# A change to a kernel

A Trainium2 kernel in raw Bass. Each change is traced through the code before it is run; then its result is given, and at the end why.

## The inputs

From the reference program:

~~~python
D_MODEL = 1024
BATCH = 1
SEQ = 512
DEPTH = 1
HEAD_DIM = 64
N_HEADS_A = 4
N_HEADS_C = 4
N_HEADS_D = 4
CONV_CH = 4 * HEAD_DIM
CONV_K = 3
MIX_WIDTH = (N_HEADS_A + N_HEADS_C + N_HEADS_D) * HEAD_DIM + CONV_CH
N_GROUPS = MIX_WIDTH // HEAD_DIM
BLOCK = 128
CMP_LEN = 32
CMP_STRIDE = 16
CMP_HIDDEN = 256
SEL_BLOCK = 64
N_SELECT = 16
NSA_WINDOW = 512
N_NSA_BRANCH = 3
DILATED_CONFIGS = ((128, 1), (512, 4), (2048, 16))
D_FF = -(-(8 * D_MODEL) // (3 * 256)) * 256
A_COLS = N_HEADS_A * HEAD_DIM + 6 * HEAD_DIM + N_NSA_BRANCH * N_HEADS_A
IN_COLS = A_COLS + 3 * CONV_CH + 3 * N_HEADS_C * HEAD_DIM + 3 * N_HEADS_D * HEAD_DIM
NEG_INF = -1e30
FORCE_SCORE = 1e6
RMS_EPS = 1e-6
DEPTH_2 = 4
N_MIXERS = 4
N_A = (DEPTH_2 + 3) // 4
N_B = (DEPTH_2 + 2) // 4
N_C = (DEPTH_2 + 1) // 4
N_D = DEPTH_2 // 4
A_HEADS = 4
A_DV = D_MODEL // A_HEADS
A_DK = A_DV // 2
A_CHUNK = 64
A_IN = 2 * A_HEADS * A_DK + 2 * A_HEADS * A_DV + 2 * A_HEADS
B_HEAD_DIM = 64
B_WINDOW = 128
def setup_inputs(seed=0):
    out = dict(first_inputs(seed))
    for name, value in second_inputs(seed + 1).items():
        if name != "x":
            out[name + "_2"] = value
    return out
def setup_inputs(seed=0):
    import zlib
    import numpy as np
    out = dict(_drawn_inputs(seed))
    spreads = {}
    factors = {'g_q_nsa': 8.0,
     'g_k_cmp': 8.0,
     'g_k_slc': 8.0,
     'g_k_win': 8.0,
     'pe_k_cmp': 6.171,
     'g_q_dil': 8.0,
     'g_k_dil': 6.82,
     'g_out': 3.294,
     'g_ffn': 4.542,
     'ada_b_2': 5.364,
     'mlstm_norm_2': 64.0,
     'swa_sinks_2': 8.0,
     'hgrn_lower_bounds_2': 5.836,
     'hgrn_norm_2': 8.0,
     'diff_norm_2': 31.824}
    for name, (base, spread) in spreads.items():
        noise = np.random.default_rng([zlib.crc32(name.encode()), seed]).standard_normal(out[name].shape)
        drawn = base * np.exp(spread * noise) if base else spread * noise
        out[name] = jnp.asarray(drawn.astype(out[name].dtype))
    for name, factor in factors.items():
        out[name] = (out[name] * factor).astype(out[name].dtype)
    return out
~~~

## The kernel

This version passes the check below. Parts that the changes do not touch are left out, as marked.

~~~python
from collections import namedtuple
from contextlib import ExitStack, contextmanager
import numpy as np
import concourse.bass as bass
import concourse.mybir as mybir
F32 = mybir.dt.float32
F32R = mybir.dt.float32r
I32 = mybir.dt.int32
ACT = mybir.ActivationFunctionType
ALU = mybir.AluOpType
AX_X = mybir.AxisListType.X
P = 128
S = 512
D = 1024
DT = D // P
HD = 64
# ... lines 17 to 24 left out
CMP_LEN, CMP_STRIDE = 32, 16
# ... lines 26 to 65 left out
    for step in HG_STEPS:
# ... lines 67 to 101 left out
def constants():
# ... lines 103 to 109 left out
    mult = (dist <= 128).astype(int) + (dist % 4 == 0) + (dist % 16 == 0)
# ... lines 111 to 127 left out
    inv = np.zeros((P, 1), np.float32)
    for b in (0, HD):
        for j in range(16):
            inv[b + j, 0] = np.float32(-1.0 if j < 8 else 1.0) * np.float32(ROPE_THETA) ** np.float32(-(j % 8) * 2.0 / 16)
    band = (P + p) - np.arange(2 * P)[None, :]
    for at in (2, 4):
        layer[at, :, 128:129] = inv
# ... lines 135 to 164 left out
def wait(eng, semaphore, value):
    if not isinstance(value, int) or value > 0:
        eng.wait_ge(semaphore, value)
# ... lines 168 to 171 left out
        n += len(tiles) + len(values) + n_gates(part) + (8 if part == "first" else 0) + DT + 2 * FT + 3 * DT
    return n
def program(nc, xT, wstream, ada, cond, cols, kept, bigc, layerc, pos, yT, parts):
    slots_total = stream_length(parts)
    ctx = ExitStack()
    with ctx:
        base = 16512
        top = [0]
        def place(name, shape, dt, at=None):
            size = int(np.prod(shape[1:]))
            if at is None:
# ... lines 183 to 220 left out
        AT = {}
        for name, at, more in (("first", s1, h_at + 5 * S), ("late", big + 13312, big + 13312 + 3104)):
            whole = place(f"att_p_{name}", [P, 4, 520], F32, at)
            p0 = 0 if name == "first" else 260
            AT[name] = dict(
                s=[whole[:, r, 0:520 - p0] for r in range(4)], p=[whole[:, r, p0:520] for r in range(4)],
                sink=[whole[:, e:4:2, 2 * P:2 * P + 1] for e in range(2)],
                pt=[place(f"att_pt_{name}{r}", [P, S], F32, (at + 2080, at + 2592, more)[r]) for r in range(3)],
                tok=[place(f"att_tok_{name}{r}", [P, P], F32, more + S + r * P) for r in range(2)])
# ... lines 230 to 251 left out
        key_rows = place("key_rows", [P, 2, 2, S], F32, ada_at)
# ... lines 253 to 271 left out
        bank = [ctx.enter_context(nc.psum_tensor(f"bank{b}", [P, S], F32)) for b in range(8)]
# ... lines 273 to 291 left out
        att_sum = ln_small[:, 1:4, :].rearrange("p a t -> p (a t)")
# ... lines 293 to 317 left out
        lb_w = small[:, 16:80]
        names = ["const_loaded", "layer_const_loaded", "pos_loaded", "hi_done", "lo_done", "slot_used", "lin_free", "value_done",
                 "ada_used", "ada_mod", "cond_loaded", "cond_done", "sil_done", "part_hi", "part_lo", "n_sq", "n_sum",
                 "n_root", "n_inv", "n_spread", "h_ready", "ln_part", "ln_pivot", "ln_centred", "ln_squared", "ln_added", "ln_residual", "ln_sum", "ln_moment",
                 "ln_var_done", "ln_root", "ln_inv", "ln_spread", "ln_times", "ln_y", "ln_x",
                 "x_scaled", "g_sq", "g_sum", "g_root", "g_inv", "g_spread", "g_out", "att_scores", "att_ready",
                 "att_exp", "att_normed", "att_turned", "att_copied", "att_pv", "att_token", "att_side", "att_out", "rms_turned", "gate_split", "ml_gw_split", "gate_in", "gate_kept_raw", "gate_turned", "gate_pre",
                 "gate_out", "blk_ready", "blk_hi_done", "blk_lo_done", "cmp_raw", "cmp_turned", "cmp_hidden", "cmp_act", "cmp_mm", "cmp_sq",
                 "cmp_root", "v_turned", "v_out", "conv_step", "dil_ready", "mix_ready", "st_scores", "st_abs", "st_log", "st_keep",
                 "st_suffix", "st_arg", "st_attn", "st_pv", "st_out", "rope_ready", "rope_turned", "rope_out",
                 "rope_ang", "ml_gate", "ml_pre", "ml_log", "ml_rows", "ml_turn", "ml_w", "ml_ms", "ml_dd", "g_kept", "g_wide",
                 "ml_spread", "ml_diag", "ml_exp", "ml_a", "ml_den", "ml_num", "ml_out", "ml_sig",
                 "hg_lb", "hg_lbe", "hg_sig", "hg_ready", "hg_late", "hg_early", "hg_mm", "hg_put", "hg_wide", "hg_diag", "hg_unpacked",
                 "hg_pv", "hg_out", "gate_kept", "swa_zero", "df_moved", "df_keys", "df_ms", "lam_in", "lam_exp", "stored", "act_chain", "dve_chain"]
        sm = namedtuple("Semaphores", names)(*[ctx.enter_context(nc.semaphore(name)) for name in names])
        raw_loaded = [ctx.enter_context(nc.semaphore(f"raw_loaded{r}")) for r in range(RING)]
        ada_loaded = [ctx.enter_context(nc.semaphore(f"ada_loaded{r}")) for r in range(ADA_RING)]
        def half(tile_index, head):
            return proj[HD * (head % 2):HD * (head % 2) + HD, tile_index, :]
        def job(q, k, width, bias_ap, values, sink=None, off=0, new_sink=False):
            return dict(q=q, k=k, w=width, bias=bias_ap, v=values, sink=sink, off=off, new_sink=new_sink)
        def unit(jobs, dest, gate=None, half=None):
            return dict(jobs=jobs, dest=dest, gate=gate, half=half, last=half != 0)
        def pair_tiles(heads):
            return [(pair, i) for pair in range(heads // 2) for i in range(TT)]
        def nsa_units():
            units = []
            for pair, i in [(pair, TT - 1 - i) for pair, i in pair_tiles(NSA_HEADS)]:
                both, w = proj[:, pair, i * P:(i + 1) * P], (i + 1) * P
                for e in range(2):
                    hd, b = 2 * pair + e, HD * e
                    tok = bias[:, hd, S - w:S]
# ... lines 350 to 356 stand in the diff
        def dil_units():
            units = []
            for pair, i in pair_tiles(4):
                both, w = proj[:, 6 + pair, i * P:(i + 1) * P], (i + 1) * P
                units.append(unit([job(both, dil_keys[:, e, pair, 0:w], w, dil_bias[:, 2 * pair + e, S - w:S],
                                       [(first_v[:, j, 256 + (2 * pair + e) * HD:256 + (2 * pair + e + 1) * HD], P)
                                        for j in range(i + 1)]) for e in range(2)], both))
            return units
        def swa_units():
            units = []
            for pair, i in pair_tiles(16):
                kv, lo = pair // 4, max(0, i - 1)
                both, w = proj[:, pair, i * P:(i + 1) * P], (i + 1 - lo) * P
                units.append(unit([job(both[HD * e:HD * e + HD, :], swa_k[HD * e:HD * e + HD, e, kv, lo * P:(i + 1) * P],
                                       w, lc[:, 512 - w:512],
                                       [(swa_v[:, j, kv, :], P) for j in range(lo, i + 1)],
                                       sink=neg_sinks[:, 2 * pair + e:2 * pair + e + 1], new_sink=i == 0, off=2 * P - w)
# ... lines 374 to 380 stand in the diff
        def df_keys_of(hd, c):
            return df_k[:, hd, :] if c else proj[:, 8 + hd, :]
        def item(src, mat, scale, gain, out, mul=None):
            return dict(src=src, mat=mat, scale=scale, gain=gain, out=out, mul=mul)
        two_halves = block64[:, HD - 1:HD + 1]
        one = ones[:, 0:1]
        def norm_sums(kind, a, b):
            per = NORM_COLS[kind]
            if kind == "in":
                g = a // 4
                return bank[6 + g][:, per * (a - 4 * g):per * (b - 4 * g)]
            if kind == 2:
                return bank[6 + a % 2][:, 0:S:P]
            if kind == 0:
                return ml_cells[:, 4 * TT + per * a:4 * TT + per * b, 0]
            return bank[NORM_SUMS[kind]][:, per * a:per * b]
        def norm_columns(kind, a, b):
            return inv_rms[:, NORM_COLS[kind] * a:NORM_COLS[kind] * b]
        def widened(it):
            return it["mat"].shape == two_halves.shape
        def norm_group(kind, items, q):
            return (NORM_EARLY[kind], len(items)) if q else (0, NORM_EARLY[kind])
        def squares_at(kind, at, t):
            return sq[max(t - 1, 0) % 2] if kind == 2 else (rt if kind in (0, 3) else sq)[at % 2]
        def first_norms():
            items = []
            for t, g in ((0, "g_q_nsa"), (1, "g_q_nsa"), (6, "g_q_dil"), (7, "g_q_dil"), (17, "g_k_dil"),
                         (18, "g_k_dil")):
                items.append(item([proj[:, t, :]], two_halves, 1.0, [col(g)], [[proj[:, t, :]]]))
            for kind, (t, g) in enumerate(((9, "g_k_slc"), (10, "g_k_win"))):
                items.append(item([proj[0:HD, t, :]], block64[0:HD, 0:2], 1.0, [col(g)[0:HD, :]],
                                  [[key_rows[HD:P, 1, kind, :], key_rows[0:HD, 0, kind, :]]]))
# ... lines 413 to 427 left out
        def mod_col(layer, sub, kind, j, n=1):
# ... lines 429 to 581 left out
                inputs = len(tiles) + len(values) + n_gates(part) + (8 if part == "first" else 0)
# ... lines 583 to 627 left out
        def _(pe):
# ... lines 629 to 639 left out
            def m_tile(k, mt, i, step, mt_step, hi, lo, chunks, parts_from=None):
# ... lines 641 to 643 left out
                for s, m in enumerate(chunks):
                    if parts_from is not None:
# ... lines 646 to 672 left out
            def value_slot(k, mt, s, i=0, step=0, between=lambda t: None):
                pe.wait_ge(sm.lo_done, k + 1 + step * i)
                hi, lo = (w[k % RING][:, :, :].rearrange("p (c t) m -> p c (t m)", c=2) for w in (w_hi, w_lo))
                for t in range(TT):
                    if s == 0:
                        pe.wait_ge(sm.lin_free, mt + t - 3 + step * i)
                    out, tok = bank[(mt + t) % 4][:, :], slice(t * P, (t + 1) * P)
                    for c in range(2):
                        d = 2 * s + c
                        mm(out, h_hi[:, d, tok], hi[:, c, :], start=d == 0, stop=False)
                        mm(out, h_hi[:, d, tok], lo[:, c, :], start=False, stop=False)
                        op = mm(out, h_lo[:, d, tok], hi[:, c, :], start=False, stop=d == DT - 1)
# ... lines 685 to 689 left out
            def value_tile(k, mt):
# ... lines 691 to 693 left out
                for t in range(TT):
                    out, tok = bank[mt % 4][:, t * P:(t + 1) * P], slice(t * P, (t + 1) * P)
                    for c in range(DT):
                        mm(out, h_hi[:, c, tok], w_hi[r][:, c, :], start=c == 0, stop=False)
                        mm(out, h_hi[:, c, tok], w_lo[r][:, c, :], start=False, stop=False)
                        op = mm(out, h_lo[:, c, tok], w_hi[r][:, c, :], start=False, stop=c == DT - 1)
# ... lines 700 to 713 left out
            def early_chunk(c):
                k, mt = n["slot"], n["mt"]
                pe.wait_ge(sm.part_hi, n["part"] + c + 1)
                for q in range(EARLY):
                    if c == 0:
                        wait(pe, sm.lin_free, mt + q - 3)
# ... lines 720 to 845 left out
            def out_spread(part, items, t):
                wait(pe, sm.g_out, n["gn"] + t - 1 if t >= 2 else 0)
# ... lines 848 to 860 left out
                        c += 1
                    if few and t == 1:
                        out_spread(part, items, t + 2)
                n.add(gn=len(items), gq=2)
                early_done()
            def attention(units, bufs, side=(6, 7), tail=False, between=lambda step: None, dense=0, banks=(0, 1)):
                a, g, u0, steps = n["att"], n["att_g"], n["unit"], steps_of(units)
                for step in range(len(steps) + 7):
                    both = len(banks) == 3
                    if step < len(steps) and not (both and step % 2):
                        wait(pe, sm.att_ready, a + step - 1)
                        for s in range(step, step + 1 + both):
                            it = units[steps[s][0]]["jobs"][steps[s][1]]
                            mm(bank[banks[s % len(banks)]][:, 0:it["w"]], it["q"], it["k"], start=True,
                               stop=True).then_inc(sm.att_scores, 1)
                    if 2 <= step <= len(steps) + 1:
                        j = step - 2
                        u, c = steps[j]
                        it = units[u]["jobs"][c]
                        if j < dense:
                            idle_products(6, 1, 384 if j == 0 else P)
                        pe.wait_ge(sm.att_exp, a + j + 1)
                        wait(pe, sm.att_copied, a + j - 1)
                        at = it["off"]
                        for t, (_, keys) in enumerate(it["v"]):
                            op = turn(bank[2 + j % 2][0:keys, t * P:(t + 1) * P], bufs["p"][j % 4][:, at:at + keys],
                                      ident)
                            at += keys
                        op.then_inc(sm.att_turned, 1)
                    if 4 <= step <= len(steps) + 3:
                        j = step - 4
                        u, c = steps[j]
# ... lines 893 to 901 stand in the diff
                        pe.wait_ge(sm.att_token, u0 + steps[step - 6][0] + 1)
                        wait(pe, sm.att_out, g - len(side) + 1)
                        turn(bank[side[g % len(side)]][:, 0:P], bufs["tok"][g % 2][:, :], ident).then_inc(sm.att_side, 1)
                        g += 1
                    between(step)
                    if tail and step > len(steps):
                        idle_products(0, 1)
                n.add(att=len(steps), unit=len(units), att_g=sum(it["last"] for it in units))
            def diff_attention():
                a, g, items = n["att"], n["att_g"], out_norms(3)
                for step in range(len(DF_UNITS) + 3):
                    if step < len(DF_UNITS):
                        hd, i = DF_UNITS[step]
                        w = (i + 1) * P
                        for c in range(2):
                            wait(pe, sm.att_ready, a + 2 * step + c - 2 if 2 * step + c >= 3 else 0)
                            if i + c == 0:
                                pe.wait_ge(sm.df_keys, hd + 1)
                            mm(bank[1 + (2 * step + c) % 3][:, 0:w], proj[:, hd, i * P:(i + 1) * P],
                               df_keys_of(hd, c)[:, 0:w], start=True, stop=True).then_inc(sm.att_scores, 1)
                    if 2 <= step <= len(DF_UNITS) + 1:
                        u = step - 2
                        pe.wait_ge(sm.att_normed, u + 1)
                        wait(pe, sm.att_copied, a + u - 1 if u >= 2 else 0)
                        for t in range(DF_UNITS[u][1] + 1):
                            op = turn(bank[4 + u % 2][:, t * P:(t + 1) * P], df_p[u % 3][:, 0, t * P:(t + 1) * P], ident)
                        op.then_inc(sm.att_turned, 1)
                    if step >= 3:
                        u = step - 3
                        hd, i = DF_UNITS[u]
                        pe.wait_ge(sm.att_copied, a + u + 1)
                        wait(pe, sm.att_out, g + u - 1 if u >= 2 else 0)
                        if step == len(DF_UNITS) + 2:
# ... lines 935 to 938 left out
                        op.then_inc(sm.att_pv, 1)
# ... lines 940 to 945 left out
            def first_values():
# ... lines 947 to 965 left out
                def spread(t):
                    wait(pe, sm.g_out, n["gn"] + (t if t < 4 else t - 1))
# ... lines 968 to 974 left out
                for s, kind in enumerate(VALUES_AND_BLOCKS):
# ... lines 976 to 978 left out
                        value_slot(k + s, mt, at, between=beside(s))
                    else:
                        kv, q = at // 4, at % 4
                        if at == 0:
                            pe.wait_ge(sm.blk_lo_done, 2)
                        pe.wait_ge(sm.lo_done, k + s + 1)
                        r, out = (k + s) % RING, bank[5][0:64, kv * 256:kv * 256 + 256]
                        for c in range(4):
                            both = blk_parts[:, kv, 4 * q + c, :, :].rearrange("p e n -> p (e n)")
                            for part_at, w in enumerate((w_hi, w_lo)):
                                rows = w[r][:, 2 * c:2 * c + 2, :].rearrange("p a m -> p (a m)")
                                op = mm(out, both, rows, start=q + c + part_at == 0, stop=q + c + part_at == 7)
                        op.then_inc(sm.slot_used, 1)
                    if s == 0:
                        pe.wait_ge(sm.gate_pre, 1)
                        for b, tile in ((0, 9), (1, 10)):
                            for t in range(TT):
                                op = turn(bank[7][:, (b * TT + t) * HD:(b * TT + t + 1) * HD],
                                          proj[HD:P, tile, t * P:(t + 1) * P], ident[HD:P, HD:P])
                        op.then_inc(sm.v_turned, 1)
                    if 1 <= s <= len(items):
                        if s == 5:
                            pe.wait_ge(sm.v_out, 1)
                        group_sum("in", items, s - 1)
                    if 6 <= s < 10:
                        spread(s - 6)
                    if s == 9:
                        hidden_turns()
                    if s == 10:
                        compressed()
                        spread(6)
                n.add(slot=len(VALUES_AND_BLOCKS), mt=TT, gn=len(items), gq=2)
# ... lines 1011 to 1017 stand in the diff
                def between(step):
                    if 3 <= step <= 13 and step % 2 == 1:
                        group_sum("first", items, (step - 3) // 2)
                    elif step == 16:
                        group_sum("first", items, 6)
                    elif step == 19:
                        idle_products(0, 1)
                        out_spread("first", items, 0)
                    elif step == 20:
                        idle_products(0, 1)
                        pe.wait_ge(sm.att_token, n["unit"] + 7)
                        out_spread("first", items, 1)
                attention(dil_units(), AT["first"], side=(6,), between=between)
            def stick_breaking():
                suffix, shut = lc[:, 384:512], lc[:, 640:768]
                def scores(hd):
                    e, q, k = hd % 2, half(4 + hd // 2, hd), half(15 + hd // 2, hd)
                    wait(pe, sm.st_arg, hd - 1)
                    for j in range(TT):
                        mm(st_score(e, j), k[:, j * P:(j + 1) * P], q[:, j * P:S], start=True, stop=False)
                        op = mm(st_score(e, j)[:, 0:P], ident, shut, start=False, stop=True)
                    op.then_inc(sm.st_scores, 1)
                def suffixes(hd):
                    e = hd % 2
                    pe.wait_ge(sm.st_keep, hd + 1)
                    for j in range(TT):
                        for jj in range(j, TT):
                            op = mm(st_score(e, j)[:, P * (jj - j):CW[j]], suffix if jj == j else ones,
                                    st_l[e][:, SO[jj]:SO[jj] + CW[jj]], start=jj == j, stop=jj == TT - 1)
                    op.then_inc(sm.st_suffix, 1)
                def values(hd):
                    e, b = hd % 2, HD * (hd % 2)
                    wait(pe, sm.st_out, hd - 1)
# ... lines 1051 to 1078 left out
            def gate_piece(g, out, chunks):
                k = n["slot"] + g
                if chunks[0] == 0:
                    wait(pe, sm.gate_kept, n["gate"] + g)
# ... lines 1083 to 1099 left out
            def mlstm():
                items = out_norms(0)
                pe.wait_ge(sm.ml_w, 1)
                def scores(hd):
                    q, k = proj[:, 2 * hd, :], proj[:, 2 * hd + 1, :]
                    wait(pe, sm.ml_a, hd)
# ... lines 1106 to 1112 left out
                for hd in range(4):
# ... lines 1114 to 1128 left out
                    wait(pe, sm.ml_out, 2 * hd)
# ... lines 1130 to 1141 left out
            def hgrn():
                def values(hd):
# ... lines 1144 to 1146 left out
                    wait(pe, sm.hg_out, hd - 1)
                    wait(pe, sm.g_kept, hd - 1)
# ... lines 1149 to 1154 left out
                for s, step in enumerate(HG_STEPS):
# ... lines 1156 to 1162 left out
                    for place_of, (hd, lv) in enumerate(step):
# ... lines 1164 to 1170 left out
                        if lv == 9:
                            wait(pe, sm.hg_wide, 2 * hd)
# ... lines 1173 to 1175 left out
                        elif lv == 8:
                            wait(pe, sm.hg_wide, 2 * hd - 1)
# ... lines 1178 to 1206 left out
            for at, part in enumerate(parts):
# ... lines 1208 to 1230 left out
                elif part == 1:
                    idle_products(6, 2)
                    pe.wait_ge(sm.mix_ready, n["mix"] + 1)
                    attention(swa_units(), AT["late"], side=(6,), dense=6, banks=(0, 1, 7))
# ... lines 1235 to 1244 left out
                residual_tiles(EARLY, h_hi, h_lo, [8], sum_squares if part == "first" else pivot(sums_out[0]))
# ... lines 1246 to 1251 left out
        def _(act):
# ... lines 1253 to 1281 left out
            def mean_squares(eps, ready):
                for c in range(DT):
                    ready(c)
                    wait(act, sm.n_sum, n["sq"] + c - 1)
# ... lines 1286 to 1306 left out
            def squares_beside(slots, ada=False, rotary=False):
                done = 0
                for m in range(DT):
# ... lines 1310 to 1316 left out
                    while m >= 4 and done < len(LN_ORDER) and LN_ORDER[done] <= m:
# ... lines 1318 to 1322 left out
                        wait(act, sm.ln_added, (DT - 1) * n["ln"] + done - 1)
# ... lines 1324 to 1345 left out
            def group_squares(kind, items, t):
                for src in items[t]["src"]:
                    wait(act, sm.g_sum, n["gt"] - (kind != 2))
# ... lines 1349 to 1379 left out
            def attention(units, bufs, between=lambda step: None):
                a, steps = n["att"], steps_of(units)
                for step in range(len(steps) + 2):
                    if step >= 2:
                        j = step - 2
                        it = units[steps[j][0]]["jobs"][steps[j][1]]
                        act.wait_ge(sm.att_turned, a + j + 1)
                        wait(act, sm.att_pv, a + j - 2)
                        r, w = it["v"][0][1], len(it["v"]) * P
                        fn(bufs["pt"][j % 3][0:r, 0:w], bank[2 + j % 2][0:r, 0:w], ACT.Copy).then_inc(sm.att_copied, 1)
                    if step < len(steps):
                        u, c = steps[step]
                        it = units[u]["jobs"][c]
                        span = slice(it["off"], it["off"] + it["w"] + (it["sink"] is not None))
                        at = 3 * (u % 4) + c
                        act.wait_ge(sm.att_ready, a + step + 1)
                        wait(act, sm.att_turned, a + step - 3)
                        fn(bufs["p"][step % 4][:, span], bufs["s"][step % 4][:, span], ACT.Exp, bias=att_min[step % 4],
                           scale=-1.0, accum_out=att_sum[:, at:at + 1]).then_inc(sm.att_exp, 1)
                    between(step)
                n.add(att=len(steps))
            def diff_attention():
                a, items = n["att"], out_norms(3)
                for step in range(len(DF_UNITS) + 2):
                    if step >= 2:
# ... lines 1405 to 1407 left out
                        wait(act, sm.att_pv, a + u - 1 if u >= 2 else 0)
# ... lines 1409 to 1421 left out
            def first_projections():
# ... lines 1423 to 1430 left out
                for s in range(len(VALUES_AND_BLOCKS)):
# ... lines 1432 to 1441 left out
                    if s == 6:
                        for rows, e in ((slice(HD, P), 0), (slice(0, HD), 1)):
                            fn(key_rows[rows, e, :, :], ones[rows, 0:1].unsqueeze(2).to_broadcast([HD, 2, S]),
# ... lines 1445 to 1453 left out
            def first_mixer():
                attention(nsa_units(), AT["first"])
                act.wait_ge(sm.att_out, 2 * TT)
                act.wait_ge(sm.conv_step, 14)
                def sizes(hd):
                    act.wait_ge(sm.st_scores, hd + 1)
                    wait(act, sm.st_attn, hd - 1)
# ... lines 1461 to 1491 left out
                attention(dil_units(), AT["first"], between)
# ... lines 1493 to 1547 left out
            def hgrn():
# ... lines 1549 to 1553 left out
                for s, step in enumerate(HG_STEPS):
# ... lines 1555 to 1563 left out
                    for hd, lv in step:
                        weights = hg_p[hd % 2]
                        if lv in (6, 7):
                            level = bank[3 + HG_SLOT[hd, lv] % 3][:, :].rearrange("p (t q) -> p t q", t=TT)
                            act.wait_ge(sm.hg_mm, HG_MM[hd, lv])
                            if lv == 6:
                                wait(act, sm.hg_pv, hd - 1)
# ... lines 1571 to 1589 left out
            def ffn():
                k, mt, m0, p0 = n["slot"], n["mt"], n["m"], n["part"]
                def up(q, i):
                    wait(act, sm.part_lo, p0 + q - 1 + 4 * i)
# ... lines 1594 to 1608 left out
            def first_input():
                def square(c):
                    wait(act, sm.n_sum, c - 1)
# ... lines 1612 to 1614 left out
                for squares, slot, highs in (((0, 1), None, (0, 1)), ((2, 3), 0, (2,)), ((4,), None, (3,)), ((), 1, (4,)),
# ... lines 1616 to 1620 left out
                    if slot is not None:
# ... lines 1622 to 1627 left out
            for at, part in enumerate(parts):
# ... lines 1629 to 1657 left out
                elif part == 1:
                    attention(swa_units(), AT["late"])
# ... lines 1660 to 1700 left out
        def _(dve):
# ... lines 1702 to 1783 left out
            def keep(tiles, values, between=lambda t: None, order=None, row=None):
                for t in range(tiles):
                    if order:
                        rope(order[t], tile_done(1))
                    elif row is not None:
# ... lines 1789 to 1805 left out
            def add_gated(slots, layer, sub, sums, following, gain_at, rotary=False):
# ... lines 1807 to 1810 left out
                if following is not None:
# ... lines 1812 to 1828 left out
                def add_square(i):
                    dve.wait_ge(sm.ln_squared, squared + i + 1)
                    wait(dve, sm.ln_added, added + i if i else 0)
# ... lines 1832 to 1875 left out
            def group_norm(items, t, banks):
                it = items[t]
                rows = it["src"][0].shape[0]
                r = bank[banks[t % len(banks)]][0:rows, :]
# ... lines 1880 to 1886 left out
                op.then_inc(sm.g_out, 1)
            def group_norms(part, items, before=lambda t: None):
                few = len(items) == 4
                for t in range(1, len(items)):
                    before(t)
                    if t == (3 if few else 4):
                        group_inverse(part, items, 1)
                    group_widen(part, items, t + 1)
                    group_norm(items, t, NORM_SPREAD[part])
                n.add(gn=len(items), part=DT, gsum=DT)
            def attention(units, bufs, side=(6, 7), between=lambda step: None, banks=(0, 1)):
                a, g, moved, steps = n["att"], n["att_g"], n["att_g"], steps_of(units)
                for step in range(len(steps) + 8):
                    if step < len(steps):
                        u, c = steps[step]
                        it = units[u]["jobs"][c]
                        s, w, sink = bufs["s"][step % 4], it["w"], it["sink"]
                        span = slice(it["off"], it["off"] + w)
                        if it["new_sink"]:
                            wait(dve, sm.att_exp, a + step - 1)
                            v.tensor_copy(bufs["sink"][step % 2], sink.unsqueeze(2).to_broadcast([P, 2, 1]))
                        dve.wait_ge(sm.att_scores, a + step + 1)
                        wait(dve, sm.att_turned, a + step - 3)
                        v.tensor_tensor_reduce(s[:, span], bank[banks[step % len(banks)]][:, 0:w], it["bias"], -SCALE,
                                               BIG if sink is None else sink, ALU.add, ALU.min,
                                               att_min[step % 4]).then_inc(sm.att_ready, 1)
                    if ends_unit(units, steps, step - 2):
                        u, c = steps[step - 2]
                        inv = att_sum[:, 3 * (u % 4):3 * (u % 4) + c + 1]
                        dve.wait_ge(sm.att_exp, a + step - 1)
                        link(v.reciprocal(inv, inv))
                        if units[u]["gate"] is not None:
# ... lines 1919 to 1927 stand in the diff
                                op = v.tensor_scalar(tok[:, e * HD:(e + 1) * HD], out[:, e * HD:(e + 1) * HD],
                                                     inv[:, e:e + 1], None, ALU.mult)
                        else:
                            tok = tok[:, half_at * HD:(half_at + 1) * HD]
                            link(v.tensor_scalar(tok, out[:, 0:HD], inv[:, 0:1], None, ALU.mult))
                            link(v.scalar_tensor_tensor(tok, out[:, HD:2 * HD], inv[:, 1:2], tok, ALU.mult, ALU.add))
                            op = v.scalar_tensor_tensor(tok, out[:, 2 * HD:3 * HD], inv[:, 2:3], tok, ALU.mult, ALU.add)
                        op.then_inc(sm.att_token, 1)
                        g += units[u]["last"]
                    if ends_unit(units, steps, step - 7) and units[steps[step - 7][0]]["last"]:
                        dve.wait_ge(sm.att_side, moved + 1)
                        v.tensor_copy(units[steps[step - 7][0]]["dest"],
                                      bank[side[moved % len(side)]][:, 0:P]).then_inc(sm.att_out, 1)
                        moved += 1
                    between(step)
                n.add(att=len(steps), att_g=moved - n["att_g"])
            def df_mean_squares(items, q):
                h0, h1 = norm_group(3, items, q)
                sums = df_first[:, TT * h0:TT * h1]
                link(v.scalar_tensor_tensor(sums, sums, P * 1e-6, sums, ALU.mult, ALU.mult))
                dve.wait_ge(sm.g_sum, n["gsum"] + h1)
                v.tensor_tensor(norm_columns(3, h0, h1), norm_sums(3, h0, h1), sums, ALU.add).then_inc(sm.df_ms, 1)
            def diff_attention():
                a, g, items = n["att"], n["att_g"], out_norms(3)
                for step in range(len(DF_UNITS) + 4):
                    if step < len(DF_UNITS):
                        w, r = (DF_UNITS[step][1] + 1) * P, step % 3
                        for c in range(2):
                            dve.wait_ge(sm.att_scores, a + 2 * step + c + 1)
                            wait(dve, sm.att_turned, a + step - 2 if step >= 3 else 0)
                            v.tensor_tensor_reduce(df_p[r][:, c, 0:w], bank[1 + (2 * step + c) % 3][:, 0:w],
                                                   lc[:, 768 - w:768], -SCALE, BIG, ALU.add, ALU.min,
                                                   df_min[r][:, c:c + 1]).then_inc(sm.att_ready, 1)
# ... lines 1961 to 1968 left out
                    if step >= 4:
                        u = step - 4
                        hd, i = DF_UNITS[u]
                        dve.wait_ge(sm.att_pv, a + u + 1)
# ... lines 1973 to 1980 left out
            def first_between(t):
# ... lines 1982 to 1988 left out
                elif t == 12:
                    link(v.memset(blk[:, :, :, :], 0.0))
                    pe_cols = col("pe", 0, 32).rearrange("p (a c) -> p a c", a=2)
                    for kv in range(2):
                        rows = slice(HD * kv, HD * kv + HD)
                        tok = proj[rows, 8, :].rearrange("p (n r) -> p r n", r=CMP_STRIDE)
                        for par in range(2):
                            for c1 in range(2):
                                op = v.tensor_tensor(
                                    blk[HD * par:HD * par + HD, kv, 8 * c1:8 * c1 + 8, 0:NCMP],
                                    tok[:, par::2, c1:c1 + NCMP],
# ... lines 2000 to 2012 left out
            def first_values():
                items = first_norms()
                dve.wait_ge(sm.v_turned, 1)
                v.tensor_copy(v_slc[:, :, 0, :], bank[7][:, 0:256].rearrange("p (t d) -> p t d", t=TT))
                v.tensor_copy(v_win[:, :, 0, :], bank[7][:, 256:512].rearrange("p (t d) -> p t d", t=TT)).then_inc(sm.v_out, 1)
                group_inverse("in", items, 0)
                group_widen("in", items, 0)
                for t in range(len(items)):
                    if t == 3:
                        dve.wait_ge(sm.slot_used, n["slot"] + VALUES_AND_BLOCKS.rindex("b") + 1)
                        v.tensor_copy(hid_raw[:, :], bank[5][0:64, :]).then_inc(sm.cmp_raw, 1)
                        group_inverse("in", items, 1)
                    group_widen("in", items, t + 1)
                    group_norm(items, t, (4,) if t < 4 else (5, 4))
                    if t == 3:
                        dve.wait_ge(sm.cmp_turned, 1)
                        v.tensor_reduce(hid_pre[:, :, :], bank[6][:, 0:256].rearrange("p (a e n) -> p a n e", a=4, e=2),
                                        AX_X, ALU.add).then_inc(sm.cmp_hidden, 1)
                n.add(gn=len(items), gsum=len(items))
                dve.wait_ge(sm.gate_out, 1)
                seen = gates.rearrange("p (t h b) -> p t h b", t=TT, b=3)[:, :, :, 0]
                v.tensor_tensor(seen, seen, lc[:, 124:248].rearrange("p (t n) -> p t n", t=TT)[:, :, 0:1].to_broadcast(
                    [P, TT, NSA_HEADS]), ALU.mult)
                dve.wait_ge(sm.cmp_root, 1)
                v.tensor_copy(vcmp[0:NCMP, 0, :], bank[6][0:NCMP, 288:352])
                link(v.reciprocal(hid_pre[0:HD, 1, :], hid_pre[0:HD, 1, :]))
                for b in (HD, 0):
                    op = v.scalar_tensor_tensor(kcmp[b:b + HD, :], bank[6][0:HD, 256:288], col("g_k_cmp")[0:HD, :],
                                                hid_pre[0:HD, 1, :], ALU.mult, ALU.mult)
                op.then_inc(sm.mix_ready, 1)
                n.add(mt=TT - 1, value=TT - 1)
                v.tensor_scalar(first_v[:, TT - 1, :], tile_done(len(VALUES_AND_BLOCKS))[:, :], rms_cols[:, TT - 1:TT], None,
                                ALU.mult).then_inc(sm.lin_free, 1)
# ... lines 2046 to 2052 stand in the diff
                def between(step):
                    if step == 18:
                        group_inverse("first", items, 0)
                        group_widen("first", items, 0)
                        group_widen("first", items, 1)
                    elif step == 21:
                        group_norm(items, 0, NORM_SPREAD["first"])
                attention(dil_units(), AT["first"], (6,), between)
            def stick_breaking():
                def scaled(hd):
                    dve.wait_ge(sm.st_abs, hd + 1)
                    for b, at, w in ST_PIECES:
                        op = v.tensor_scalar(st_z[hd % 2][:, at:at + w], bank[3 * (hd % 2) + b][:, 0:w], SCALE, None,
                                             ALU.mult)
                    link(op)
                def keep(hd):
                    dve.wait_ge(sm.st_log, hd + 1)
                    v.scalar_tensor_tensor(st_l[hd % 2][:, :], st_z[hd % 2][:, :], 0.0, st_e[hd % 2][:, :], ALU.max,
                                           ALU.add).then_inc(sm.st_keep, 1)
                def less(hd):
                    dve.wait_ge(sm.st_suffix, hd + 1)
                    for b, at, w in ST_PIECES:
                        op = v.tensor_tensor(st_e[hd % 2][:, at:at + w], st_z[hd % 2][:, at:at + w],
                                             bank[3 * (hd % 2) + b][:, 0:w], ALU.subtract)
                    op.then_inc(sm.st_arg, 1)
                def output(hd):
                    dve.wait_ge(sm.st_pv, hd + 1)
                    b = HD * (hd % 2)
                    v.tensor_copy(half(4 + hd // 2, hd), bank[6 + hd % 2][b:b + HD, :]).then_inc(sm.st_out, 1)
                scaled(0)
                scaled(1)
                keep(0)
                keep(1)
# ... lines 2086 to 2251 left out
            def hgrn():
                def late_update(hd, lv):
                    if lv == 0:
                        return
                    wait(dve, sm.hg_mm, HG_MM[hd, lv - 1])
# ... lines 2257 to 2264 left out
                def put(hd, lv):
# ... lines 2266 to 2268 left out
                    wait(dve, sm.hg_put, HG_PUT[hd, lv] - 1)
                    if lv == 0:
                        wait(dve, sm.hg_unpacked, hd - 1)
# ... lines 2272 to 2276 left out
                def gate_low(k, part):
# ... lines 2278 to 2280 left out
                    half = slice(4 * part, 4 * part + 4)
                    op = v.tensor_tensor(w_lo[k % RING][:, half, :], raw[k % RING][:, half, :],
                                         w_hi[k % RING][:, half, :].bitcast(F32), ALU.subtract)
# ... lines 2284 to 2321 left out
            def ffn(ahead, layer):
# ... lines 2323 to 2342 left out
                if ahead is not None:
                    n.add(cond=1)
                    dve.wait_ge(sm.cond_done, n["cond"])
                with dve.Fori(0, 5) as i:
                    for q in range(4):
                        if ahead is not None:
# ... lines 2349 to 2351 left out
                    if ahead is not None:
                        ada_out(0, i)
                for q in range(20, 22):
                    if ahead is not None:
# ... lines 2356 to 2358 left out
                if ahead is not None:
# ... lines 2360 to 2375 left out
            for at, part in enumerate(parts):
# ... lines 2377 to 2397 left out
                elif part == 1:
                    dve.wait_ge(sm.rope_out, n["rope"])
                    v.tensor_copy(lam_w[:, 4:5], eps6).then_inc(sm.mix_ready, 1)
                    attention(swa_units(), AT["late"], (6,), banks=(0, 1, 7))
# ... lines 2402 to 2421 left out
                else:
# ... lines 2423 to 2425 left out
                    add_gated(3, layer, 1, sums_down, None if ahead is None else (ahead, 0), 2 * part + 1,
                              rotary=ahead in (1, 3))
                    layer_norm(ahead is not None)
def slot_rows(w, columns):
    rows = w.shape[0] // P
    slots = []
    for c in columns:
        t = w[:, c:c + P].reshape(rows, P, P).transpose(1, 0, 2)
        for r in range(0, rows, 8):
            s = np.zeros((P, 8, P), w.dtype)
            s[:, 0:min(8, rows - r), :] = t[:, r:r + 8, :]
            slots.append(s.reshape(P, SLOT))
    return slots
def weight_stream(a, parts):
    out = []
    every = [j * P for j in range(DT)]
    for part in parts:
        if part == "first":
            w_in, w_out, gate, up, down = (a[k][0] for k in ("w_in", "w_out", "w_gate", "w_up", "w_down"))
        else:
            name = ("mlstm", "swa", "hgrn", "diff")[part]
            w_in, w_out = a[f"{name}_w_in_2"][0], a[f"{name}_w_out_2"][0]
            both, down = a["ffn_w_in_2"][part], a["ffn_w_out_2"][part]
            gate, up = both[:, :FF], both[:, FF:]
# ... lines 2450 to 2520 left out
~~~

## The check

Each version is built for the chip and then run in the instruction-level simulator with its race detector on. The run must end, and the outputs must be finite and agree with the reference within bounds. A version can fail by a data race, a semaphore race, a deadlock, NaN or inf, wrong values, a read of memory that it has not written, or a refusal by the build. The simulator fills memory that was never written with NaN and refuses most reads of bytes that still belong to an earlier tile.

## Change 1, to the kernel above

~~~diff
--- before.py
+++ after.py
@@ -350,7 +350,7 @@
                     jobs = [job(both[b:b + HD, :], kcmp[b:b + HD, 0:NCMP], NCMP,
                                 cmp_bias[:, hd, i * NCMP:(i + 1) * NCMP], [(vcmp[0:NCMP, 0, :], NCMP)])]
                     for kind, v in ((0, v_slc), (1, v_win)):
-                        jobs.append(job(both, key_rows[:, e, kind, 0:w], w, tok,
+                        jobs.append(job(both[b:b + HD, :], key_rows[b:b + HD, e, kind, 0:w], w, tok,
                                         [(v[:, j, 0, :], P) for j in range(i + 1)]))
                     units.append(unit(jobs, both, gates[:, i * 12 + hd * 3:i * 12 + hd * 3 + 3], e))
             return units
@@ -374,7 +374,13 @@
                                    for e in range(2)], both))
             return units
         def steps_of(units):
-            return [(u, c) for u in range(len(units)) for c in range(len(units[u]["jobs"]))]
+            together = 2 if units[0]["half"] is not None else 1
+            return [(u, c) for u0 in range(0, len(units), together) for c in range(len(units[u0]["jobs"]))
+                    for u in range(u0, u0 + together)]
+        def value_bank(units, u):
+            if units[u]["half"] is None:
+                return bank[4 + u % 2]
+            return bank[4 + u // 2 % 2][:, 3 * HD * (u % 2):3 * HD * (u % 2) + 3 * HD]
         def ends_unit(units, steps, j):
             return 0 <= j < len(steps) and steps[j][1] == len(units[steps[j][0]]["jobs"]) - 1
         DF_UNITS = [(hd, i) for hd in range(8) for i in range(TT)]
@@ -893,9 +899,9 @@
                         it = units[u]["jobs"][c]
                         pe.wait_ge(sm.att_copied, a + j + 1)
                         if c == 0:
-                            wait(pe, sm.att_token, u0 + u - 1)
+                            wait(pe, sm.att_token, u0 + (u - 1 if units[u]["half"] is None else u // 2 * 2 - 2))
                         for t, (v, keys) in enumerate(it["v"]):
-                            op = mm(bank[4 + u % 2][:, c * HD:(c + 1) * HD], bufs["pt"][j % 3][0:keys, t * P:(t + 1) * P],
+                            op = mm(value_bank(units, u)[:, c * HD:(c + 1) * HD], bufs["pt"][j % 3][0:keys, t * P:(t + 1) * P],
                                     v, start=t == 0, stop=t == len(it["v"]) - 1)
                         op.then_inc(sm.att_pv, 1)
                     if ends_unit(units, steps, step - 6) and units[steps[step - 6][0]]["last"]:
@@ -1011,7 +1017,7 @@
                 idle_products(7, 1)
             def first_mixer():
                 pe.wait_ge(sm.mix_ready, 1)
-                attention(nsa_units(), AT["first"], side=(6,), tail=True, dense=1)
+                attention(nsa_units(), AT["first"], side=(6,), tail=True, dense=1, banks=(0, 1, 7))
                 stick_breaking()
                 pe.wait_ge(sm.dil_ready, 1)
                 items = out_norms("first")
@@ -1919,9 +1925,9 @@
                             link(v.tensor_tensor(inv, inv, units[u]["gate"], ALU.mult))
                     if ends_unit(units, steps, step - 5):
                         u, c = steps[step - 5]
-                        inv, out = att_sum[:, 3 * (u % 4):3 * (u % 4) + c + 1], bank[4 + u % 2]
+                        inv, out = att_sum[:, 3 * (u % 4):3 * (u % 4) + c + 1], value_bank(units, u)
                         tok, half_at = bufs["tok"][g % 2], units[u]["half"]
-                        dve.wait_ge(sm.att_pv, a + step - 4)
+                        dve.wait_ge(sm.att_pv, a + step - 4 + (half_at == 0))
                         wait(dve, sm.att_side, g - 1)
                         if half_at is None:
                             for e in range(2):
@@ -2046,7 +2052,7 @@
                 dve.wait_ge(sm.lin_free, n["mt"])
                 dve.wait_ge(sm.mix_ready, 1)
             def first_mixer():
-                attention(nsa_units(), AT["first"], (6,))
+                attention(nsa_units(), AT["first"], (6,), banks=(0, 1, 7))
                 stick_breaking()
                 dve.wait_ge(sm.dil_ready, 1)
                 items = out_norms("first")
~~~

### Trace

1. Hunks in order.
   - `nsa_units` jobs c=1,2: query and `key_rows` are cut to partitions b..b+63.
   - `steps_of` interleaves the two halves of a pair. New `value_bank` puts both halves in bank 4 + (u//2)%2, columns 192*(u%2) to +192.
   - PE value products: new bank choice and a new `att_token` wait.
   - PE NSA call: score banks (0, 1, 7).
   - DVE token step: `value_bank`, and `att_pv` one higher for half 0.
   - DVE NSA call: the same three banks.

2. Operands of the narrowed products. `first_norms` writes `key_rows[HD:P, 1, kind, :]` and `key_rows[0:HD, 0, kind, :]`. For e=0 the job reads rows 0:64 at index 0; for e=1 it reads rows 64:128 at index 1. Those are exactly the normed halves. ACT fills `key_rows` for (HD:P, 0) and (0:HD, 1) from a `ones` column (its scale is not printed); were these not zero, the passing full-height product would mix heads. Dropping a zero half changes no sum. Both operands start at partition 0 or 64, legal row positions, and c=0 already has that form.

3. Row tiles. Do the concurrent 64-row products share a bank? The Trainium skill (PSUM page) warns that different row tiles must not write one bank at once. Steps s and s+1 use banks s%3 and (s+1)%3 of (0,1,7), always different. Step s+3 returns to the bank only after DVE has read it. No shared bank arises.

4. Order of steps. There are 16 NSA units with three jobs, 48 steps. Pair 0 gives (0,0),(1,0),(0,1),(1,1),(0,2),(1,2); pair p occupies 6p..6p+5, even unit ending at 6p+4 and odd at 6p+5. PE, ACT and DVE all call `steps_of`, so no engine keeps the old order. DIL and SWA units have `half=None`, so `together` is 1 and their order stays.

5. Score banks. PE at even step issues s=step and step+1 after `wait(pe, sm.att_ready, a + step - 1)`, meaning steps 0..step-2 are reduced. The prior bank users are step-3 and step-2, both covered. At step 2 the banks are 7 and 0: bank 0's step 0 needs `att_ready` 1, which is the wait. At step 46 banks 1 and 7 replace 43 and 44, and the wait is 45. 48 is even, so `step + 1` never exceeds 47. DVE uses the same `banks[step % len(banks)]`. At step 0 banks 0 and 1 are written at once; in the old code step 1 waited for a+0, so that access was no better guarded before.

6. Is bank 7 free when NSA begins? Printed readers are the `v_turned` copies (ending with `v_out`), and the second "in" sums through `group_inverse("in", items, 1)`. Both precede DVE's `mix_ready` increment, and PE does `pe.wait_ge(sm.mix_ready, 1)`. DVE also waits for `gate_out` and `cmp_root` before that increment, which covers the gate chain as far as printed. `idle_products(7, 1)` is PE's own earlier work. ACT's lines 1445 to 1453 are left out. During NSA the side bank is 6 and dense idle work goes to 6, so nothing printed touches 7.

7. After NSA: tail `idle_products(0, 1)` runs from step 49, where PE has waited for `att_exp` a+48, hence all 48 reductions. Bank 0's last reader is step 45. Stick breaking can reuse 0..5 and 7: the same exp wait covers the scores, and the side step 53 waits for `att_token` u0+16, covering banks 4 and 5.

8. Value bank reuse. Pair p writes bank 4+p%2, last used by pair p-2, units 2p-4 and 2p-3. The wait is u0 + 2p - 2, thus tokens of units 0..2p-3. For p=0 it is negative, for p=1 zero with u0=0; `wait` skips both. For p=2, units 4 and 5 wait for 2, not... the formula gives 4//2*2-2 = 2, units 0 and 1 complete, both owners of bank 4. For p=7 it gives 12, units 0..11, including pair 5. Exact.

9. Does DVE read a half while PE writes the other half of the same bank? The even unit ends at j=6p+4 and is read at DVE step 6p+9. The wait is a+6p+9-4+1 = a+6p+6, the pair's last product. The odd unit at step 6p+10 waits for a+6p+6 as well. No PE write to that bank remains until pair p+2, held by step 8. The collision the PSUM page warns of is closed.

10. Accumulation bits. `start=t == 0` clears the whole bank's bits, though not its data. Every job's t loop ends with its own stop before another job's start, even interleaved, so no group is open when another starts. 384 fp32 columns fit the 512 of a bank.

11. Can the longer wait deadlock? DVE at step 6p+9 needs pv 6p+5, issued at PE step 6p+9. That is odd, so no scores there; its turn j=6p+7 needs exp 6p+8, hence DVE step 6p+7, passed. ACT's copy of 6p+5 needs only turned 6p+6. PE's score wait at 6p+8 is a+6p+7, DVE step 6p+6. PE's preceding side step, for pair p-1 at 6p+5, needs the token of DVE step 6p+4. The c=0 wait at PE step 6p+4 needs DVE step 6p-2. Everything points backwards. Last pair: DVE step 51 wants a+48, PE step 51 supplies it; PE's last side at 53 and DVE's copy at 54 lie within 55 and 56 trips.

12. `att_sum` columns 3*(u%4)+c. Unit 4 first overwrites column 0 at ACT step 12, after `att_ready` a+13. Unit 0's last read is DVE step 9, unit 1's step 10, both ahead of DVE step 12 on a FIFO engine. Unit 5 at 13 replaces unit 1: safe. The reciprocals at 6p+6 and 6p+7 wait for exp 6p+5 and 6p+6, covering all three columns.

13. Token and dest. `tok[g % 2]` gets both halves before g rises at the odd unit. The reuse wait `att_side` g-1 is met at PE step 6g-1, before DVE step 6g+9. The transpose waits for the odd unit's token. `dest` overwrites the query at DVE step 6p+12, after both halves' scores at 6p+5. The rings `p`, `s`, `pt`, `att_min` are indexed by step, with unchanged waits, so reordering does not alter them.

14. Python forms. `value_bank` returns the tensor for None and a slice otherwise; both accept `[:, ...]`. `None == 0` adds False, an integer sum. `ends_unit` tests c against that unit's three jobs. ACT's waits for 2*TT=8 `att_out` still match 8 pairs.

15. Weighing: no fault stands. The riskiest new access is DVE's read of the even half in a bank shared with the odd half's products, closed by `dve.wait_ge(sm.att_pv, a + step - 4 + (half_at == 0))`; next is bank 7 at entry, closed by `mix_ready` as far as printed lines show. The forecast is a pass, with residual doubt in unprinted ACT readers of bank 7.

Verdict before the run: it passes the check (chance of passing: 88 in 100).

### Result

The version passed the check. It also gave the right result on a Trainium2 chip.

## Why change 1 passed

A near version failed with a data race:

~~~text
PsumBankConflict: PSUM bank conflict (core 0): DVE READ(bank4) and the earlier PE WRITE(bank4) both use PSUM bank 4, partitions 0-31, and nothing orders them: the earlier instruction is PE instruction #801 and engine DVE is only synchronized with PE instructions through #796.
Prior Instruction I-3480 :  PE Matmult out=[dt.float32@bank4_set+320:[[512, 128], [1, 64]]] in=[dt.float32@v_win_94_set+384:[[512, 128], [1, 64]], dt.float32@att_pt_first2_99_set+384:[[512, 128], [1, 128]]] start_tensor_calc=False stop_tensor_calc=True tile_size=(128, 128) tile_position=(0, 0)  update:S[att_pv]++1
[cut]
~~~

From that version to this one:

~~~diff
--- before.py
+++ after.py
@@ -1928,5 +1928,5 @@
                         inv, out = att_sum[:, 3 * (u % 4):3 * (u % 4) + c + 1], value_bank(units, u)
                         tok, half_at = bufs["tok"][g % 2], units[u]["half"]
-                        dve.wait_ge(sm.att_pv, a + step - 4)
+                        dve.wait_ge(sm.att_pv, a + step - 4 + (half_at == 0))
                         wait(dve, sm.att_side, g - 1)
                         if half_at is None:
~~~

The riskiest spot is the even half's token. `value_bank` gives both halves of a pair one bank, and `steps_of` places the odd half's last window product after the even half's. Pair p's even unit ends at job 6p+4 and the odd one at 6p+5.

DVE reads the even half at its step 6p+9. The old wait `a + step - 4` is met at a+6p+5, so job 6p+5 may still be writing. `(half_at == 0)` raises it to a+6p+6, the pair's last product.

The near version's message shows that product: `bank4_set+320` is 192 + 128, the odd half's third block, with `v_win` and `update:S[att_pv]++1`. DVE was synchronized only through PE #796, not #801. The pair is likely the first: `+384` is the fourth key block (i = 3), which pair 4 shares.

The skill's PSUM page gives the deciding rule: engines must be kept apart by bank and quadrant, even on disjoint columns. The message applies it.

Bank reuse is held by `u // 2 * 2 - 2`: units 4 and 5 wait for tokens of 0 and 1. Before the change, units alternated banks 4 and 5, so the odd unit wrote elsewhere.

The trace in hindsight. The forecast was right. Step 9 decided it: it asked whether DVE reads one half while PE writes the other, and counted a+6p+6 at both token steps. The near run confirms that this wait is needed. Step 8's reuse count and step 11's backward waits also recount correctly. One word of step 11 is too strong: ACT's copy of 6p+5 does not need "only" turned 6p+6, since `wait(act, sm.att_pv, a + j - 2)` also asks for a+6p+3. PE supplies that at its step 6p+6, so it points backwards too and the conclusion stands. Step 6 rested partly on left-out ACT lines for bank 7, and step 2 on an unprinted scale for the `ones` fill. The simulator pass settles both doubts for the check. The right result on the chip agrees, without proving every schedule there.

To carry over. When two interleaved units are moved into one PSUM bank, recount each reader's wait against the last write to that bank by either unit, not only against the product it reads.
